# A change to a kernel

A Trainium2 kernel in raw Bass. Each change is traced through the code before it is run; then its result is given, and at the end why.

## The inputs

From the reference program:

~~~python
D_MODEL = 1024
BATCH = 1
SEQ = 1024
DEPTH = 1
PLE_DIM = 256
BRANCH_WIDTH = D_MODEL // 2
HEAD_DIM = 128
RET_HEADS = BRANCH_WIDTH // HEAD_DIM
GDN_HEADS = BRANCH_WIDTH // HEAD_DIM
LRU_WIDTH = BRANCH_WIDTH
LRU_BLOCKS = 8
LRU_C = 8.0
CONV_WIDTH = 4
CHUNK = 64
N_BRANCHES = 3
ROPE_BASE = 10000.0
N_EXPERTS = 64
TOP_K = 8
N_GROUPS = 8
TOPK_GROUPS = 4
EXPERT_FF = 256
SHARED_FF = 256
ROUTED_SCALE = 2.5
MOE_BLOCK = 256
LN_EPS = 1e-5
DN_ALPHA = (2 * DEPTH) ** 0.25
DN_BETA = (8 * DEPTH) ** -0.25
IN_SPLITS = (BRANCH_WIDTH, BRANCH_WIDTH, BRANCH_WIDTH, BRANCH_WIDTH,
             3 * BRANCH_WIDTH, BRANCH_WIDTH, GDN_HEADS, GDN_HEADS,
             LRU_WIDTH, LRU_WIDTH,
             N_BRANCHES * D_MODEL)
D_IN = sum(IN_SPLITS)
kernel_name = 'hybrid_ret_gdn_rglru_moe_deepnorm'
~~~

The reference program's inputs, by name, type and shape:

~~~text
x: float32 [1, 1024, 1024]
p: float32 [1, 1, 1024, 256]
ln_in_g: float32 [1024]
ln_in_b: float32 [1024]
w_in: float32 [1, 1024, 8200]
b_in: float32 [1, 8200]
ret_norm_g: float32 [1, 512]
ret_norm_b: float32 [1, 512]
gdn_conv_w: float32 [1, 4, 1536]
gdn_a_log: float32 [1, 4]
gdn_dt_bias: float32 [1, 4]
gdn_norm_g: float32 [1, 128]
lru_conv_w: float32 [1, 4, 512]
lru_conv_b: float32 [1, 512]
lru_w_r: float32 [1, 8, 64, 64]
lru_b_r: float32 [1, 512]
lru_w_i: float32 [1, 8, 64, 64]
lru_b_i: float32 [1, 512]
lru_lambda: float32 [1, 512]
w_branch: float32 [1, 3, 512, 1024]
w_out: float32 [1, 1024, 1024]
ln1_g: float32 [1, 1024]
ln1_b: float32 [1, 1024]
router_w: float32 [1, 1024, 64]
router_b: float32 [1, 64]
exp_w_gu: float32 [1, 64, 1024, 512]
exp_w_down: float32 [1, 64, 256, 1024]
sh_w_gu: float32 [1, 1024, 512]
sh_w_down: float32 [1, 256, 1024]
ple_w_e: float32 [1, 256, 1024]
ple_w_g: float32 [1, 1024, 1024]
ple_b_g: float32 [1, 1024]
ln2_g: float32 [1, 1024]
ln2_b: float32 [1, 1024]
~~~

## The kernel

This version passes the check below. Parts that the changes do not touch are left out, as marked.

~~~python
import math
from contextlib import ExitStack
import numpy as np
import concourse.bass as bass
from concourse import mybir
F32 = mybir.dt.float32
I32 = mybir.dt.int32
ALU = mybir.AluOpType
ACT = mybir.ActivationFunctionType
AX = mybir.AxisListType
P = 128
SEQ = 1024
D = 1024
NT = SEQ // P
KD = D // P
# ... lines 16 to 18 left out
HALF = 512
# ... lines 20 to 23 left out
RING = 5
PADR = 2 * P
QD = D // 4
QC = QD // 32
# ... lines 28 to 32 left out
LEVELS = 7
# ... lines 34 to 54 left out
CONSTS = {}
# ... lines 56 to 69 left out
def _const_plan():
    at = 0
    for name, n in (("ident", P), ("upper", P), ("level", LEVELS * P), ("rmask", H * P), ("rqdec", H * P),
                    ("rkdec", H), ("cos", NT * 64), ("sin", NT * 64),
                    ("ranks", NE), ("caps", NE), ("quad", 1)):
        CONSTS[name] = (at, n)
# ... lines 76 to 79 left out
def constant_table():
    out = np.zeros((P, N_CONSTS), np.float32)
    def put(name, a):
        at, n = CONSTS[name]
# ... lines 84 to 88 left out
    level = np.zeros((P, LEVELS, P))
    for s in range(LEVELS):
        b = 1 << s
        level[:, s, :] = (row // (2 * b) == col // (2 * b)) & ((col // b) % 2 == 1) & ((row // b) % 2 == 0)
    put("level", level)
# ... lines 94 to 108 left out
    put("ranks", np.broadcast_to(PLACES, (P, NE)))
# ... lines 110 to 112 left out
def chained(eng, sem, start=0):
    n = [start]
    def link(ins):
        n[0] += 1
        ins.then_inc(sem, 1)
        eng.wait_ge(sem, n[0])
    return link
ARENA = 53000
def build(nc, a, out):
    ctx = ExitStack()
    with ctx:
        stage_sems = []
        def sem(name):
            stage_sems.append(nc.alloc_semaphore(name=name))
            return stage_sems[-1]
        def end_stage():
            nc.all_engine_barrier()
            nc.clear_and_free_semaphores(list(stage_sems))
            stage_sems.clear()
            nc.all_engine_barrier()
        A = ctx.enter_context(nc.sbuf_tensor("arena", [P, ARENA], F32))
# ... lines 134 to 139 stand in the diff
        y_d = {n: nc.dram_tensor(f"y_{n}_scratch", (P, CH, SEQ), F32).ap() for n in ("ret", "lru")}
        top = [0]
        def carve(n, at=None):
            at0 = top[0] if at is None else at
            if at is None:
                top[0] += n
            assert at0 + n <= ARENA, (at0, n)
            return A[:, at0:at0 + n]
        cst = carve(N_CONSTS)
        cols = carve(N_COLS)
        def const(name):
            at, n = CONSTS[name]
            return cst[:, at:at + n]
        def col(name, i, n=1):
            at, _ = COLS[name]
            return cols[:, at + i:at + i + n]
        ident = const("ident")
        nhalf = carve(64)
# ... lines 158 to 169 left out
        pads_in = nc.alloc_semaphore(name="pads_in")
# ... lines 171 to 185 left out
        def lay(start, end):
            at = [start]
            def take(n):
                at[0] += n
                assert at[0] <= end, (at[0], end)
# ... lines 191 to 203 left out
        def ln_apply(link, dst, t, mv, rstd, g_row, b_row):
            link(nc.vector.scalar_tensor_tensor(dst[:, t, :], dst[:, t, :], mv[:, t, 0:1], g_row, ALU.subtract, ALU.mult))
            return nc.vector.scalar_tensor_tensor(dst[:, t, :], dst[:, t, :], rstd[:, t:t + 1], b_row, ALU.mult, ALU.add)
        def rstd_tile(pool, rstd, mv, t, stat, done, done0):
            pool.wait_ge(stat, t + 1)
            nc.gpsimd.tensor_scalar(rstd[:, t:t + 1], mv[:, t, 1:2], LN_EPS, None, ALU.add).then_inc(done, 1)
            pool.wait_ge(done, done0 + 2 * t + 1)
            nc.gpsimd.tensor_tensor(rstd[:, t:t + 1], rstd[:, t:t + 1], nhalf[:, 0:1], ALU.pow).then_inc(done, 1)
# ... lines 212 to 220 left out
        zero, pad_id = take(D), take(2 * P)
# ... lines 222 to 224 left out
        qTs, kTs, qTd, sT, on, yt = (carve(W) for _ in range(6))
# ... lines 226 to 229 left out
        assert top[0] <= L_RAW
        a_id, a_gb, a_par, a_x, a_chain = sem("a_ident"), sem("a_gb"), sem("a_params"), [sem(f"a_x{i}") for i in range(4)], sem("a_chain")
        a_zero, a_pad = sem("a_zero"), sem("a_pad")
        a_stat, a_rstd, a_h, a_tp, a_hT = (sem(n) for n in ("a_stat", "a_rstd", "a_h", "a_tp", "a_hT"))
        (r_grp, r_job, r_evD, r_evA, r_chain, r_rot, r_tq, r_tk, r_qT, r_kT, r_qTd, r_sc, r_sT, r_dS, r_S,
         r_o, r_var, r_rstd, r_on, r_to, r_yt, r_y) = (sem("r_" + n) for n in (
# ... lines 236 to 247 left out
            for k in range(KD):
                last = nc.tensor.matmul(PS[:, bank, :], wt[:, k, ct * P:(ct + 1) * P],
                                        hT[:, k, half * HALF:(half + 1) * HALF],
                                        start=(k == 0), stop=(k == KD - 1))
            return last
        with nc.Block() as block:
            @block.sync
            def _(sp):
                xv = a["x"][0].rearrange("(t p) d -> p t d", p=P)
                for i in range(2):
                    sp.dma_start(h[:, 2 * i:2 * i + 2, :], xv[:, 2 * i:2 * i + 2, :]).then_inc(a_x[i], 16)
                sp.dma_start(ring[0], w_cols(R_GROUPS[0], W)).then_inc(r_w[0], 16)
                for i in range(2, 4):
                    sp.dma_start(h[:, 2 * i:2 * i + 2, :], xv[:, 2 * i:2 * i + 2, :]).then_inc(a_x[i], 16)
                sp.dma_start(bias3, row("b_in", 0, 3 * W)).then_inc(r_par, 16)
                sp.dma_start(ring[1], w_cols(R_GROUPS[1], W)).then_inc(r_w[1], 16)
                for i in range(2):
                    sp.dma_start(pad_id[:, i * P:(i + 1) * P], row("pad_id", 0, P)).then_inc(a_pad, 16)
                sp.wait_ge(a_zero, 1)
# ... lines 267 to 272 stand in the diff
                sp.dma_start(slot_d.rearrange("(b p) a -> b (p a)", p=2 * P), pad_id[0:NBLK // 2, :]).then_inc(pads_in, 16)
                sp.wait_ge(a_h, NT)
                sp.dma_start(h_d, h).then_inc(h_saved, 16)
                for g in range(2, 6):
                    sp.wait_ge(r_grp, g - 1)
                    sp.dma_start(ring[g % 2], w_cols(R_GROUPS[g], W)).then_inc(r_w[g % 2], 16)
                sp.wait_ge(r_job, 40)
                sp.dma_start(g_ring[0], w_cols(G_GROUPS[0], W)).then_inc(g_w[0], 16)
                sp.wait_ge(r_y, NT)
                sp.dma_start(y_d["ret"], yr).then_inc(ret_saved, 16)
            @block.tensor
            def _(pe):
                def freed(job):
                    if job < 0:
                        return
                    if job < 24:
                        pe.wait_ge(r_evD, job + 1)
                    else:
                        pe.wait_ge(r_evA, job - 23)
# ... lines 292 to 375 left out
                    lru_quarter(t, 3)
                    pe.wait_ge(r_on, t + 1)
                    if t:
                        pe.wait_ge(r_yt, t)
                    for hh in range(H):
                        hs = slice(hh * P, (hh + 1) * P)
                        last = nc.tensor.transpose(PS[:, 7, hs], on[:, hs], ident)
                    last.then_inc(r_to, 1)
            @block.scalar
            def _(act):
                act.dma_start(ident, a["consts"][:, 0:P]).then_inc(a_id, 16)
                act.dma_start(g_row, row("ln_in_g", 0, D)).then_inc(a_gb, 16)
                act.dma_start(b_row, row("ln_in_b", 0, D)).then_inc(a_gb, 16)
                act.dma_start(cst[:, P:N_CONSTS], a["consts"][:, P:N_CONSTS]).then_inc(a_par, 16)
                act.dma_start(cols, a["cols"]).then_inc(a_par, 16)
                for i in range(2 * NT):
                    t, j = i // 2, i % 2
                    act.wait_ge(a_tp, i + 1)
# ... lines 394 to 400 stand in the diff
                    act.wait_ge(r_job, job + 1)
                    if g == 4:
                        if j == 0:
                            act.wait_ge(h_saved, 16)
                        nc.scalar.activation(raw_l[:, j // 2, 3 + half:3 + half + HALF], PS[:, job % 2, :],
                                             ACT.Identity, bias=col("b_lx", j // 2)).then_inc(r_evA, 1)
                    else:
                        nc.scalar.activation(yl[:, j // 2, half:half + HALF], PS[:, job % 2, :],
                                             ACT.Gelu_apprx_tanh, bias=col("b_lg", j // 2)).then_inc(r_evA, 1)
                for j in range(8):
                    act.wait_ge(r_job, 24 + j + 1)
                    nc.scalar.activation(yr[:, j // 2, (j % 2) * HALF:(j % 2 + 1) * HALF], PS[:, j % 2, :], ACT.Silu,
                                         bias=col("b_rg", j // 2)).then_inc(r_evA, 1)
                def turned(t):
                    act.wait_ge(r_tq, t + 1)
                    if t:
                        act.wait_ge(r_sc, t)
                        act.wait_ge(r_qTd, t)
                    nc.scalar.activation(qTs, PS[:, 2, :], ACT.Copy).then_inc(r_qT, 1)
                    act.wait_ge(r_tk, t + 1)
                    nc.scalar.activation(kTs, PS[:, 3, :], ACT.Copy).then_inc(r_kT, 1)
# ... lines 422 to 436 left out
            def _(v):
# ... lines 438 to 463 left out
                def rotate(t):
# ... lines 465 to 469 left out
                    for src, dst in ((q3, qr), (k3, kr)):
                        x4 = src[:, t, :].rearrange("p (h f c) -> p h f c", h=H, f=2)
                        d4 = dst.rearrange("p (h f c) -> p h f c", h=H, f=2)
# ... lines 473 to 517 left out
            def _(pool):
# ... lines 519 to 522 left out
                nc.gpsimd.memset(zero, 0.0).then_inc(a_zero, 1)
# ... lines 524 to 555 left out
        assert top[0] == G_RING and R_RING + KD * W <= G_RING
# ... lines 557 to 559 left out
        assert top[0] == G_Y + NT * W
# ... lines 561 to 565 left out
        assert top[0] <= R_RING
# ... lines 567 to 569 left out
        (l_par, l_chain, l_z, l_exp, l_lam, l_xc, l_gate, l_gev, l_mz, l_th, l_a, l_in, l_sq,
         l_y, l_st) = (sem("l_" + n) for n in (
# ... lines 572 to 574 left out
        assert top[0] <= L_YL
        kd = tok3(carve(NT * W, L_YL))
        Pm, nwT, vnew, sq, on = E, eg, kbT, Bt[0], E
# ... lines 578 to 581 left out
        m_wg, m_wb = ([sem(f"m_w{n}{i}") for i in range(2)] for n in "gb")
# ... lines 583 to 590 left out
        top[0] = CONSTS["rmask"][0]
# ... lines 592 to 603 left out
        assert top[0] <= CONSTS["sin"][0] + CONSTS["sin"][1]
        (g_par, g_grp, g_job, g_ev, g_chain, g_cv, g_si, g_sqr, g_rows, g_rowsb, g_small, g_nea, g_bae, g_act, g_ssn, g_rn, g_sm, g_cum,
         g_cume, g_exp, g_fac, g_one) = (sem("g_" + n) for n in (
             "par", "grp", "job", "ev", "chain", "cv", "si", "sqr", "rows", "rows_sb", "small", "nea", "bae", "act", "ssn", "rn", "sm",
             "cum", "cume", "exp", "fac", "one"))
        (p_tk, p_tv, p_gb, p_rb, p_kq, p_kk, p_kbT, p_em, p_eg, p_Ee, p_k, p_v, p_B, p_at, p_qd, p_X0) = (sem("p_" + n) for n in (
            "tk", "tv", "gb", "rb", "kq", "kk", "kbT", "em", "eg", "Ee", "k", "v", "B", "at", "qd", "X0"))
        (i_M, i_P, i_Pc, i_U, i_X, i_T, i_Tc) = (sem("i_" + n) for n in ("mask", "P", "Pc", "U", "X", "T", "Tc"))
        (c_wT, c_wTc, c_vn, c_vnc, c_o, c_dS, c_S, c_sq, c_ss, c_rs, c_on, c_to, c_y) = (sem("c_" + n) for n in (
# ... lines 613 to 622 left out
        with nc.Block() as block:
# ... lines 624 to 849 left out
            def _(act):
# ... lines 851 to 914 left out
                def turned(i):
                    act.wait_ge(i_T, i + 1)
                    dst = X if i < NT else Xt
                    nc.scalar.activation(dst[:, i % NT, :], PS[:, i % 2, :], ACT.Copy).then_inc(i_Tc, 1)
                for t in range(NT):
                    turned(t)
                for i in range(NT, LEVELS * NT + 2):
                    if i < LEVELS * NT:
# ... lines 923 to 927 left out
                        nc.scalar.activation(Pm[i % 2], PS[:, 2 + i % 2, :], ACT.Copy).then_inc(i_Pc, 1)
                    if NT <= i - 2 < (LEVELS - 1) * NT:
                        turned(i - 2)
                def w_rows(t):
# ... lines 932 to 934 left out
                    nc.scalar.activation(nwT[t % 2], PS[:, 2, :], ACT.Copy).then_inc(c_wTc, 1)
                act.wait_ge(p_qd, NT)
                w_rows(0)
                for t in range(NT):
# ... lines 939 to 941 left out
                    nc.scalar.activation(vnew[t % 2], PS[:, 3, :], ACT.Copy).then_inc(c_vnc, 1)
# ... lines 943 to 949 left out
            def _(v):
# ... lines 951 to 993 left out
                def conv(c):
# ... lines 995 to 1000 left out
                    dst = ctmp[c % 2]
                    link(nc.vector.tensor_scalar(dst, raw[:, c, 3:3 + SEQ], tap[3], None, ALU.mult))
                    for j in range(3):
                        ins = nc.vector.scalar_tensor_tensor(dst, raw[:, c, j:j + SEQ], tap[j], dst, ALU.mult, ALU.add)
# ... lines 1005 to 1085 left out
                for i in range(NT, LEVELS * NT):
                    s, t = i // NT, i % NT
                    dst = X if s < LEVELS - 1 else Xt
                    v.wait_ge(i_U, i - NT + 1)
                    nc.vector.tensor_tensor(dst[:, t, :], dst[:, t, :], PS[:, 4 + i % 2, :], ALU.subtract).then_inc(i_X, 1)
# ... lines 1091 to 1121 left out
            def _(pool):
# ... lines 1123 to 1127 left out
                def level_mask(i):
                    s, t = i // NT, i % NT
                    mask = const("level")[:, s * P:(s + 1) * P].unsqueeze(1).broadcast_to([P, H, P])
# ... lines 1131 to 1171 left out
        assert top[0] <= G_RING
        v_sum = carve(HALF, G_RING)
        assert G_RING + HALF <= M_W0
# ... lines 1175 to 1177 left out
        assert G_Y + CH * SEQ <= O_W
        TS = [carve(4 * HALF, O_W + i * 4 * HALF).rearrange("p (k s) -> p k s", k=4) for i in (2, 0, 1, 3)]
        m_y2 = sem("m_y_lru")
        m_y = sem("m_y_ret")
        m_p, m_b, m_act, m_dve, m_t, m_s, m_acc, m_chain = (sem("m_" + n) for n in (
# ... lines 1183 to 1188 left out
        with nc.Block() as block:
# ... lines 1190 to 1244 left out
            def _(act):
                act.dma_start(ys[0], y_d["ret"]).then_inc(m_y, 16)
                act.dma_start(ys[2], y_d["lru"]).then_inc(m_y2, 16)
                for i in range(UNITS):
# ... lines 1249 to 1251 left out
                    nc.scalar.activation(sg[0, 1], PS[:, 7 * i % 4, :], ACT.Copy).then_inc(m_act, 1)
# ... lines 1253 to 1257 left out
            def _(v):
                link = chained(v, m_chain)
                def sums(i, which):
                    w = wm[i % 2]
                    S1, S2, S3, S4 = WS
                    dst, x, y, op = {1: (S1, quarter(w, 1, 0), quarter(w, 1, 1), ALU.add),
# ... lines 1264 to 1270 left out
                    nc.vector.tensor_tensor(dst, x, y, op).then_inc(m_s, 1)
# ... lines 1272 to 1282 left out
                for i in range(UNITS):
                    def add(idx, dst, src):
                        v.wait_ge(m_p, 7 * i + idx + 1)
                        nc.vector.tensor_tensor(dst, src, PS[:, (7 * i + idx) % 4, :], ALU.add).then_inc(m_dve, 1)
# ... lines 1287 to 1300 left out
                    for q, (c, half) in enumerate(BLOCKS):
                        v.wait_ge(m_b, 4 * i + q + 1)
                        v.wait_ge(m_act, 5 * i + 2 + q)
                        dst = mT[:, i // 3 * 2 + c, half * HALF:(half + 1) * HALF]
                        if i % 3 == 0:
                            nc.vector.tensor_tensor(dst, PS[:, 4 + q, :], sg[c, half], ALU.mult).then_inc(m_acc, 1)
                        else:
                            link(nc.vector.tensor_tensor(prod[q % 2], PS[:, 4 + q, :], sg[c, half], ALU.mult))
                            v.wait_ge(m_acc, 4 * (i - 1) + q + 1)
                            nc.vector.tensor_tensor(dst, dst, prod[q % 2], ALU.add).then_inc(m_acc, 1)
# ... lines 1311 to 1328 left out
        E_GU = R2 + 3264
        assert E_GU == R2 + 2 * D + NT * 15 + KD * NE + NE + NT * NG * NG + NT
        sh_gu = take(KD * 2 * FF).rearrange("p (k n) -> p k n", k=KD)
        sh_dn = take(2 * D).rearrange("p (f n) -> p f n", f=2)
        E_ROWS = E_GU + KD * 2 * FF + 2 * D
        G = take(NT * NE)
        sc, sel, rep = (take(NT * NE) for _ in range(3))
        m8 = take(NT * NG * 8)
        gsc, rank, gmask = (take(NT * NG) for _ in range(3))
        cmp_, eqv = (take(NT * NG * NG) for _ in range(2))
        t8 = take(NT * 8)
        den = take(NT)
        strict, ones = take(P), take(P)
        tot, off = (take(NT * NE) for _ in range(2))
        cnt, nblk, spill, one_e, cap_e, base_e = (take(NE) for _ in range(6))
        upto, eq_e, place = take(NE), take(NE), take(NE)
        over = take(NT * NE)
        e_col = take(6)
        slot_f, spill_f = take(P), take(P)
# ... lines 1348 to 1353 stand in the diff
        pt = take(NT * PLE).rearrange("p (t n) -> p t n", t=NT)
        pT = take(2 * SEQ).rearrange("p (f s) -> p f s", f=2)
        bg_row = take(D)
        pg = [carve(HALF, R3 + i * HALF) for i in range(2)]
        GU, DN = KD * 2 * FF, 2 * D
        NS = NE - 1
        gu = [carve(GU, at).rearrange("p (k n) -> p k n", k=KD) for at in (E_GU, base, base + GU, hT_at, hT_at + GU)]
        dn = [carve(DN, at).rearrange("p (f n) -> p f n", f=2) for at in [E_GU + GU] + [AC + i * DN for i in range(RING - 1)]]
        sl, hidT = ([carve(2 * rank_rows(0), R2 + (2 * n + i) * 2 * rank_rows(0)) for i in range(2)] for n in range(2))
        rows_at = lay(E_ROWS, R3)
        xgA = [rows_at(4 * QD) for _ in range(2)]
        xgB = [rows_at(3 * QD) for _ in range(2)]
        gtA, gtB = ([rows_at(NE) for _ in range(2)] for _ in range(2))
        xg_spill, gt_spill, yo_spill = rows_at(D), rows_at(NE), rows_at(D)
        quad_i = rows_at(4 * P).bitcast(I32)
        X_SIZE = KD * 224
        assert 8 * rank_rows(0) <= 2 * D and rank_rows(0) <= 224
        xT = [carve(X_SIZE, R3 + 2048 + i * X_SIZE) for i in range(2)]
        yoA = [carve(D, at) for at in (R3, R2 + 2 * D)]
        yoB = [carve(D, at) for at in (R3 + D, R3 + 2048 + 2 * X_SIZE)]
        assert 2048 + 2 * X_SIZE + D <= 2 * SEQ + NT * PLE + 2 * SEQ + D
        take = lay(R3 + 2 * SEQ + NT * PLE + 2 * SEQ + D, R3_END)
        gateA, gateB = ([take(2)[:, 0:1] for _ in range(2)] for _ in range(2))
        gate_spill = take(2)[:, 0:1]
        i_row, o_row = (take(2).bitcast(I32)[:, 0:1] for _ in range(2))
        acc = h
        n_g, n_b = carve(D, hT_at), carve(D, hT_at + D)
        n_stats = carve(NT * 12, R2 + 2 * D).rearrange("p (t j s) -> p t j s", t=NT, j=2)
        n_mv = carve(NT * 2, R2 + 2 * D + NT * 12).rearrange("p (t s) -> p t s", t=NT)
        n_rs = carve(NT, R2 + 2 * D + NT * 14)
        end_stage()
        o_par, o_h = sem("o_params"), sem("o_h")
        o_job, o_res, o_chain, o_stat, o_rstd, o_n, o_tp, o_hT, o_st = (sem("o_" + n) for n in (
            "job", "res", "chain", "stat", "rstd", "norm", "tp", "hT", "st"))
# ... lines 1388 to 1393 stand in the diff
            sem("f_" + n) for n in ("gu", "sl", "up", "hid", "dn", "acc", "tp", "pT", "pl", "lg", "sg", "pr", "chain", "st",
                                    "slots_in", "slots_quad", "slots_t", "slots_int"))
        x_wg, x_wd = ([sem(f"x_w{n}{i}") for i in range(RING)] for n in "gd")
        x_inA, x_inB = ([sem(f"x_in{n}{i}") for i in range(2)] for n in "AB")
        (x_gate, x_xt, x_xa, x_xv, x_g, x_u, x_sl, x_hid, x_dn, x_ya, x_yv, x_out) = (sem("x_" + n) for n in (
            "gate", "xt", "xa", "xv", "g", "u", "sl", "hid", "dn", "ya", "yv", "out"))
        (s_w, s_idx, s_in, s_gate, s_xt, s_xe, s_gu, s_sl, s_hid, s_dn, s_y, s_out) = (sem("s_" + n) for n in (
# ... lines 1401 to 1409 stand in the diff
        def more(r):
            return place_rows(r) - P
        def groups(r):
            return -(-more(r) // 32)
        def width(r):
            return P + 32 * groups(r)
        def landed(r, second):
            return sum(16 * ((groups(q) if second else 4) + 1) for q in range(r % 2, r + 1, 2) if more(q) or not second)
        def chunks(r):
            return sum(2 if more(q) else 1 for q in range(r))
        def pair(r):
            return 2 * (r % 3)
        def table(eng, ap, i, most):
            return eng.value_load(ap[0:1, bass.ds(i, 1)], min_val=0, max_val=most)
        def n_spills(eng):
            return eng.value_load(spills[0:1, 0:1], min_val=1, max_val=OVB)
        def by_k(ap, n):
            return ap[:, 0:KD * n].rearrange("p (k n) -> p k n", k=KD)
        def by_f(ap, n):
            return ap[:, 0:2 * n].rearrange("p (f n) -> p f n", f=2)
        def bank4(b, n):
            return PS[:, b, 0:4 * n].rearrange("p (k n) -> p k n", k=4)
        def bank2(b, n):
            return PS[:, b, 0:2 * n].rearrange("p (f n) -> p f n", f=2)
        with nc.Block() as block:
            @block.sync
            def _(sp):
                sp.dma_start(h, h_d).then_inc(o_h, 16)
                sp.dma_start(g_row, row("ln1_g", 0, D)).then_inc(o_par, 16)
                sp.dma_start(b_row, row("ln1_b", 0, D)).then_inc(o_par, 16)
                sp.dma_start(wr, a["router_w"].rearrange("(k p) e -> p k e", p=P)).then_inc(e_par, 16)
                sp.dma_start(rb, row("router_b", 0, NE)).then_inc(e_par, 16)
                sp.dma_start(ltg, a["before"].rearrange("(a n) -> a n", a=1).broadcast_to([P, NT * NG * NG])).then_inc(e_par, 16)
# ... lines 1443 to 1454 stand in the diff
                sp.dma_start(gt_d[0:SEQ, :].rearrange("(t p) e -> p t e", p=P),
# ... lines 1456 to 1465 stand in the diff
                        sp.wait_ge(f_dn, 2 * NT)
                    elif r == 1:
                        sp.wait_ge(f_pl, 2 * NT)
                    elif r < RING:
# ... lines 1470 to 1476 stand in the diff
                        sp.wait_ge(x_dn, chunks(r - RING + 1))
                    sp.dma_start(dn[r % RING], dn_v[bass.ds(e, 1)].rearrange("a p f n -> p (a f) n")).then_inc(x_wd[r % RING], 16)
                sp.wait_ge(e_tab, 1)
                weights_in(0)
                for i in range(2):
                    sp.wait_ge(e_slots[i], 8 * NT * TOPK)
                slot_v = slot_d.rearrange("(b p) a -> b (p a)", p=P)
                sp.dma_start(slot_f, slot_v[0:P, :]).then_inc(f_sl2, 16)
                sp.dma_start(spill_f[0:OVB, :], slot_v[P:NBLK, :]).then_inc(f_sl2, 16)
                sp.wait_ge(f_pr, 2 * NT)
                sp.dma_start(acc_d[0:SEQ, :].rearrange("(t p) d -> p t d", p=P), acc).then_inc(f_st, 16)
                for r in range(1, NS):
                    weights_in(r)
                sp.wait_ge(x_u, NS - RING + 1)
                sp.dma_start(n_g, row("ln2_g", 0, D)).then_inc(n_par, 16)
                sp.dma_start(n_b, row("ln2_b", 0, D)).then_inc(n_par, 16)
                sp.wait_ge(x_u, NS - RING + 2)
                sp.wait_ge(x_dn, chunks(NS - RING + 2))
                n = n_spills(sp)
# ... lines 1496 to 1502 stand in the diff
                for i in range(4):
                    sp.dma_start(acc[:, 2 * i:2 * i + 2, :], av[:, 2 * i:2 * i + 2, :]).then_inc(n_in[i], 16)
                ov = out[0].rearrange("(t p) d -> t p d", p=P)
                for t in range(NT):
                    sp.wait_ge(n_out, t + 1)
                    sp.dma_start(ov[t], acc[:, t, :]).then_inc(n_st, 16)
                sp.wait_ge(n_st, 16 * NT)
            @block.tensor
            def _(pe):
                def turn_tile(t):
                    pe.wait_ge(o_n, t + 1)
                    for j in range(2):
                        i = 2 * t + j
                        if i >= 2:
                            pe.wait_ge(o_hT, i - 1)
                        for c in range(4):
                            k = 4 * j + c
                            last = nc.tensor.transpose(PS[:, i % 2, c * P:(c + 1) * P], h[:, t, k * P:(k + 1) * P], ident)
# ... lines 1521 to 1639 left out
                    return last
                def down(weights, hid, lo, n, bank):
                    for j in range(2):
                        for f in range(2):
                            last = nc.tensor.matmul(PS[0:n, bank + j, :], hid[:, f, lo:lo + n], weights[:, f, j * HALF:(j + 1) * HALF],
                                                    start=(f == 0), stop=(f == 1))
                    return last
                def down_two(weights, hid, n, bank):
                    for f in range(2):
                        for j in range(2):
                            last = nc.tensor.matmul(PS[64 * j:64 * j + n, bank, :], hid[:, f, P:P + n], weights[:, f, j * HALF:(j + 1) * HALF],
                                                    start=(f == 0), stop=(f == 1))
                    return last
                def down_four(weights, hid, n, bank):
                    for f in range(2):
                        for j in range(2):
                            at = 64 * j + 32 * f
                            last = nc.tensor.matmul(PS[at:at + n, bank, :], hid[:, f, P:P + n], weights[:, f, j * HALF:(j + 1) * HALF],
                                                    start=True, stop=True, tile_position=(0, at))
# ... lines 1659 to 1665 stand in the diff
                        pe.wait_ge(x_ya, chunks(r - 2))
                        pe.wait_ge(x_yv, chunks(r - 2))
                    x = by_k(xT[r % 2], width(r))
                    gate_up(gu[r % RING], x, n, pair(r), 0).then_inc(x_g, 1)
                    gate_up(gu[r % RING], x, n, pair(r), 1).then_inc(x_u, 1)
                pe.sem_inc(s_dn, 1)
                pe.wait_ge(f_int, 1)
                hidden(0)
                for r in range(NS):
                    n = place_rows(r)
                    if r == 1:
                        pe.wait_ge(f_pr, 2 * NT)
                    if r + 1 < NS:
                        hidden(r + 1)
                    pe.wait_ge(x_hid, r + 1)
                    pe.wait_ge(x_wd[r % RING], 16 * (r // RING) + 16)
                    if r:
                        pe.wait_ge(x_ya, chunks(r - 1) + 1)
                        pe.wait_ge(x_yv, chunks(r - 1) + 1)
                    else:
                        pe.wait_ge(f_pr, 2 * NT)
                    down(dn[r % RING], by_f(hidT[r % 2], n), 0, P, 6).then_inc(x_dn, 1)
                    if more(r) > 64:
                        down(dn[r % RING], by_f(hidT[r % 2], n), P, more(r), pair(r)).then_inc(x_dn, 1)
                    elif more(r) > 32:
                        down_two(dn[r % RING], by_f(hidT[r % 2], n), more(r), pair(r)).then_inc(x_dn, 1)
                    elif more(r):
                        down_four(dn[r % RING], by_f(hidT[r % 2], n), more(r), pair(r)).then_inc(x_dn, 1)
                n = n_spills(pe)
                with pe.Fori(0, n) as j:
# ... lines 1696 to 1700 left out
                        last = nc.tensor.transpose(PS[:, k // 4, (k % 4) * P:(k % 4 + 1) * P], xg_spill[:, k * P:(k + 1) * P], ident)
                    last.then_inc(s_xt, 1)
                    pe.wait_ge(s_w, 32 * j + 32)
                    pe.wait_ge(s_xe, 2 * j + 2)
                    pe.wait_ge(x_hid, NS - 1)
                    pe.wait_ge(x_ya, chunks(NS - 1))
                    pe.wait_ge(x_yv, chunks(NS - 1))
                    gate_up(gu[RING - 1], by_k(xT[1], P), P, 2, 0)
                    gate_up(gu[RING - 1], by_k(xT[1], P), P, 2, 1).then_inc(s_gu, 1)
                    pe.wait_ge(s_hid, j + 1)
                    pe.wait_ge(x_ya, chunks(NS))
                    pe.wait_ge(x_yv, chunks(NS))
                    pe.wait_ge(s_y, 2 * j + 2)
                    down(dn[RING - 1], by_f(hidT[1], P), 0, P, 6).then_inc(s_dn, 1)
            @block.scalar
            def _(act):
                for i in range(2 * NT):
                    t, j = i // 2, i % 2
# ... lines 1719 to 1724 stand in the diff
                    half, f = q // 2, q % 2
                    act.wait_ge(f_gu, 2 * q + 1)
                    nc.scalar.activation(hid[:, f, half * HALF:(half + 1) * HALF], PS[:, 4 + 2 * (q % 2), :], ACT.Silu).then_inc(f_sl, 1)
                    act.wait_ge(f_gu, 2 * q + 2)
                    if q >= 2:
                        act.wait_ge(f_hid, q - 1)
                    nc.scalar.activation(up[q % 2], PS[:, 5 + 2 * (q % 2), :], ACT.Copy).then_inc(f_up, 1)
                for i in range(NT // 2):
                    act.wait_ge(f_tp, i + 1)
                    nc.scalar.activation(pT[:, :, 2 * i * P:(2 * i + 2) * P].rearrange("p f (t s) -> p t f s", t=2),
                                         PS[:, 4 + i % 2, :].rearrange("p (t f s) -> p t f s", t=2, f=2),
                                         ACT.Copy).then_inc(f_pT, 1)
                for q in range(2 * NT):
                    act.wait_ge(f_lg, q + 1)
                    nc.scalar.activation(pg[q % 2], pg[q % 2], ACT.Sigmoid).then_inc(f_sg, 1)
                def y_half(r, out, gate, n, c, bank):
                    act.wait_ge(x_gate, c + 1)
                    if r >= 2:
                        act.wait_ge(x_out, 16 * chunks(r - 1))
                    act.wait_ge(x_dn, c + 1)
                    last = nc.scalar.activation(out[r % 2][0:n, 0:HALF], PS[0:n, bank, :], ACT.Copy, scale=gate[r % 2][0:n, :])
                    if n <= 32:
                        last = nc.scalar.activation(out[r % 2][0:n, HALF:2 * HALF], PS[64:64 + n, bank, :], ACT.Copy,
# ... lines 1748 to 1763 left out
                with act.Fori(0, n) as j:
                    act.wait_ge(s_xt, j + 1)
                    nc.scalar.activation(by_k(xT[1], P)[:, 0:4, :], bank4(0, P), ACT.Copy).then_inc(s_xe, 1)
# ... lines 1767 to 1770 left out
                    nc.scalar.activation(yo_spill[:, 0:HALF], PS[:, 6, :], ACT.Copy, scale=gate_spill).then_inc(s_y, 1)
            @block.vector
            def _(v):
# ... lines 1774 to 1776 left out
                for job in range(2 * NT):
# ... lines 1778 to 1781 left out
                    if j:
                        v.wait_ge(o_res, job + 1)
                        ln_stats(v, link, h, st, mv, t).then_inc(o_stat, 1)
                        if t:
                            v.wait_ge(o_rstd, 2 * t)
                            ln_apply(link, h, t - 1, mv, rstd, g_row, b_row).then_inc(o_n, 1)
                v.wait_ge(o_rstd, 2 * NT)
                ln_apply(link, h, NT - 1, mv, rstd, g_row, b_row).then_inc(o_n, 1)
# ... lines 1790 to 1845 left out
                link(nc.vector.tensor_scalar(place[0:NE, :], const("ranks")[0:NE, :], rank_col, None, ALU.is_equal))
# ... lines 1847 to 1881 left out
                for q in range(2 * NT):
                    t, j = q // 2, q % 2
                    v.wait_ge(f_dn, q + 1)
                    dst = acc[:, t, j * HALF:(j + 1) * HALF]
                    nc.vector.scalar_tensor_tensor(dst, dst, ALPHA, PS[:, 6 + q % 2, :], ALU.mult, ALU.add).then_inc(f_acc, 1)
# ... lines 1887 to 1909 left out
                for q in range(2 * NT):
# ... lines 1911 to 1914 left out
                    dst = acc[:, t, j * HALF:(j + 1) * HALF]
                    nc.vector.tensor_tensor(dst, dst, pg[q % 2], ALU.add).then_inc(f_pr, 1)
# ... lines 1917 to 1925 left out
                def y_half(r, out, gate, n, c, bank):
# ... lines 1927 to 1930 left out
                    if n <= 32:
                        v.wait_ge(x_ya, c + 1)
                        for j in range(2):
                            dst = out[r % 2][0:n, j * HALF:(j + 1) * HALF]
                            last = nc.vector.scalar_tensor_tensor(dst, PS[64 * j + 32:64 * j + 32 + n, bank, :], g, dst,
# ... lines 1936 to 1941 left out
                def gates_in(r):
# ... lines 1943 to 1947 left out
                    nc.vector.tensor_scalar(gateA[r % 2], gtA[r % 2][:, bass.ds(e, 1)], 1.0, None, ALU.mult).then_inc(x_gate, 1)
                    if more(r):
                        v.wait_ge(x_inB[r % 2], landed(r, True))
                        nc.vector.tensor_scalar(gateB[r % 2][0:more(r), :], gtB[r % 2][0:more(r), bass.ds(e, 1)], 1.0, None,
# ... lines 1952 to 1975 left out
                with v.Fori(0, n) as j:
# ... lines 1977 to 1979 left out
                    nc.vector.tensor_scalar(gate_spill, gt_spill[:, bass.ds(e, 1)], 1.0, None, ALU.mult).then_inc(s_gate, 1)
# ... lines 1981 to 1985 left out
                    v.wait_ge(s_gate, j + 1)
                    v.wait_ge(s_dn, j + 2)
                    nc.vector.tensor_scalar(yo_spill[:, HALF:2 * HALF], PS[:, 7, :], gate_spill, None, ALU.mult).then_inc(s_y, 1)
                link = chained(v, n_chain)
                for t in range(NT):
                    v.wait_ge(n_in[t // 2], 16)
                    ln_stats(v, link, acc, n_stats, n_mv, t).then_inc(n_stat, 1)
                v.wait_ge(n_par, 32)
                for t in range(NT):
                    v.wait_ge(n_rstd, 2 * (t + 1))
                    ln_apply(link, acc, t, n_mv, n_rs, n_g, n_b).then_inc(n_out, 1)
            @block.gpsimd
            def _(pool):
                for t in range(NT):
                    rstd_tile(pool, rstd, mv, t, o_stat, o_rstd, 0)
                for q in range(4):
                    half, f = q // 2, q % 2
                    hs = hid[:, f, half * HALF:(half + 1) * HALF]
# ... lines 2004 to 2010 stand in the diff
                        i = t * TOPK + k
                        if i >= 2:
                            pool.wait_ge(e_slots[i % 2], 16 * (i // 2))
                        nc.gpsimd.indirect_dma_start(
                            out=slot_d, out_offset=bass.IndirectOffsetOnAxis(ap=pos_i[:, i:i + 1], axis=0),
                            in_=tok_id[:, t:t + 1], in_offset=None).then_inc(e_slots[i % 2], 16)
                def gather(rows, table, at, n, done):
                    nc.gpsimd.indirect_dma_start(
                        out=rows[0:n, :], out_offset=None, in_=table,
                        in_offset=bass.IndirectOffsetOnAxis(ap=at, axis=0)).then_inc(done, 16)
                def gather_place(r):
                    block, i = 2 * PLACES[r], r % 2
                    for g in range(4):
                        gather(xgA[i][:, g * QD:(g + 1) * QD], hq_d, quad_i[:, g * P + block:g * P + block + 1], P, x_inA[i])
                    gather(gtA[i], gt_d, slot_i[:, block:block + 1], P, x_inA[i])
                    if more(r):
                        for g in range(groups(r)):
                            gather(xgB[i][:, g * QD:(g + 1) * QD], hq_d, quad_i[:, g * P + block + 1:g * P + block + 2], P, x_inB[i])
                        gather(gtB[i], gt_d, slot_i[0:more(r), block + 1:block + 2], more(r), x_inB[i])
                def add_rows(rows, block, n):
                    nc.gpsimd.indirect_dma_start(
                        out=acc_d, out_offset=bass.IndirectOffsetOnAxis(ap=slot_i[0:n, block:block + 1], axis=0),
                        in_=rows[0:n, :], in_offset=None, compute_op=ALU.add).then_inc(x_out, 16)
                def add_place(r):
                    c, block = chunks(r), 2 * PLACES[r]
                    if c:
                        pool.wait_ge(x_out, 16 * c)
                    else:
                        pool.wait_ge(f_st, 16)
                    pool.wait_ge(x_ya, c + 1)
                    pool.wait_ge(x_yv, c + 1)
                    add_rows(yoA[r % 2], block, P)
                    if more(r):
                        pool.wait_ge(x_ya, c + 2)
                        pool.wait_ge(x_yv, c + 2)
                        add_rows(yoB[r % 2], block + 1, more(r))
# ... lines 2047 to 2052 stand in the diff
                gather_place(0)
                gather_place(1)
                for r in range(2, NS + 3):
                    if r < NS:
                        pool.wait_ge(x_xt, chunks(r - 1))
                        pool.wait_ge(x_gate, chunks(r - 1))
                        gather_place(r)
                    elif r == NS:
                        gather(xg_spill, hx_d, slot_i[:, 2 * NS:2 * NS + 1], P, s_in)
                        gather(gt_spill, gt_d, slot_i[:, 2 * NS:2 * NS + 1], P, s_in)
                    if 0 <= r - 4 < NS:
                        add_place(r - 4)
                add_place(NS - 1)
                pool.wait_ge(x_out, 16 * chunks(NS))
                n = n_spills(pool)
                with pool.Fori(0, n) as j:
                    pool.wait_ge(s_in, 32 * j + 32)
                    pool.nop(nofuse=True)
                    nc.gpsimd.tensor_copy(o_row, slot_i[:, bass.ds(j + 2 * NS, 1)]).then_inc(s_idx, 1)
                    nc.gpsimd.tensor_copy(i_row, slot_i[:, bass.ds(j + 2 * NS + 1, 1)]).then_inc(s_idx, 1)
# ... lines 2073 to 2076 left out
                    nc.gpsimd.indirect_dma_start(out=xg_spill, out_offset=None, in_=hx_d,
                                                 in_offset=bass.IndirectOffsetOnAxis(ap=i_row, axis=0)).then_inc(s_in, 16)
                    nc.gpsimd.indirect_dma_start(out=gt_spill, out_offset=None, in_=gt_d,
                                                 in_offset=bass.IndirectOffsetOnAxis(ap=i_row, axis=0)).then_inc(s_in, 16)
                    pool.wait_ge(s_y, 2 * j + 4)
                    pool.nop(nofuse=True)
                    nc.gpsimd.indirect_dma_start(out=acc_d, out_offset=bass.IndirectOffsetOnAxis(ap=o_row, axis=0),
# ... lines 2084 to 2120 left out
    before = np.broadcast_to(np.arange(NG)[None, :] < np.arange(NG)[:, None], (NT, NG, NG))
# ... lines 2122 to 2128 left out
def kernel(**inputs):
# ... lines 2130 to 2133 left out
    a = {n: nc.dram_tensor(f"in_{n}", x.shape, F32, kind="ExternalInput").ap() for n, x in arrays.items()}
    out = nc.dram_tensor("out", (1, SEQ, D), F32, kind="ExternalOutput").ap()
# ... lines 2136 to 2138 left out
~~~

## The check

Each version is built for the chip and then run in the instruction-level simulator with its race detector on. The run must end, and the outputs must be finite and agree with the reference within bounds. A version can fail by a data race, a semaphore race, a deadlock, NaN or inf, wrong values, a read of memory that it has not written, or a refusal by the build. The simulator fills memory that was never written with NaN and refuses most reads of bytes that still belong to an earlier tile.

## Change 1, to the kernel above

~~~diff
--- before.py
+++ after.py
@@ -134,6 +134,7 @@
         PS = ctx.enter_context(nc.psum_tensor("banks", [P, 8, 512], F32))
         h_d = nc.dram_tensor("h_scratch", (P, NT, D), F32).ap()
         hx_d = nc.dram_tensor("hx_scratch", (SEQ + PADR, D), F32).ap()
+        hp_d = nc.dram_tensor("hp_scratch", (SEQ + PADR, D), F32).ap()
         gt_d = nc.dram_tensor("gt_scratch", (SEQ + PADR, NE), F32).ap()
         acc_d = nc.dram_tensor("acc_scratch", (SEQ + PADR, D), F32).ap()
         slot_d = nc.dram_tensor("slot_scratch", (NBLK * P, 1), F32).ap()
@@ -267,6 +268,7 @@
                 for i in range(2):
                     pads = slice(SEQ + i * P, SEQ + (i + 1) * P)
                     sp.dma_start(hx_d[pads, :], zero).then_inc(pads_in, 16)
+                    sp.dma_start(hp_d[pads, :], zero).then_inc(pads_in, 16)
                     sp.dma_start(acc_d[pads, :], zero).then_inc(pads_in, 16)
                     sp.dma_start(gt_d[pads, :], zero[:, 0:NE]).then_inc(pads_in, 16)
                 sp.wait_ge(a_zero, 2)
@@ -394,7 +396,7 @@
                     nc.scalar.activation(hT[:, 4 * j:4 * j + 4, t * P:(t + 1) * P],
                                          PS[:, 4 + i % 4, :].rearrange("p (c s) -> p c s", c=4), ACT.Copy).then_inc(a_hT, 1)
                 act.wait_ge(a_par, 32)
-                act.wait_ge(pads_in, 112)
+                act.wait_ge(pads_in, 144)
                 def lru_evacuate(job):
                     g, j = job // 8, job % 8
                     half = (j % 2) * HALF
@@ -1348,6 +1350,8 @@
         slot_q = carve(4 * P, R2 + 2 * D + NT * 15)
         we = carve(2 * D, R2).rearrange("p (f n) -> p f n", f=2)
         up = [carve(HALF, R2 + i * HALF) for i in range(2)]
+        hp = [carve(D, CONSTS["level"][0] + i * D) for i in range(2)]
+        assert CONSTS["level"][0] + 2 * D <= CONSTS["ranks"][0]
         wg = carve(KD * D, base).rearrange("p (j k n) -> p j k n", j=2, k=KD)
         take = lay(R3, R3_END)
         hid = take(2 * SEQ).rearrange("p (f s) -> p f s", f=2)
@@ -1388,6 +1392,7 @@
         e_par, e_lg, e_sc, e_chain, e_g, e_st, e_msk, e_tot, e_cnt, e_rank, e_cap, e_cols, e_rows, e_tab, e_pos = (
             sem("e_" + n) for n in ("par", "logits", "scores", "chain", "gates", "store", "mask", "totals", "count", "rank",
                                     "capacity", "cols", "rows", "tables", "pos"))
+        o_perm, o_sp = sem("o_perm"), [sem(f"o_store_perm{i}") for i in range(2)]
         e_slots = [sem(f"e_slots{i}") for i in range(2)]
         f_w, f_p, f_bg, f_wg, f_we = (sem("f_" + n) for n in ("w", "p", "bg", "wg", "we"))
         f_gu, f_sl, f_up, f_hid, f_dn, f_acc, f_tp, f_pT, f_pl, f_lg, f_sg, f_pr, f_chain, f_st, f_sl2, f_slq, f_stp, f_int = (
@@ -1401,9 +1406,8 @@
             "w", "idx", "in", "gate", "xt", "xe", "gu", "sl", "hid", "dn", "y", "out"))
         n_go, n_par, n_in = sem("n_go"), sem("n_par"), [sem(f"n_in{i}") for i in range(4)]
         n_chain, n_stat, n_rstd, n_out, n_st = (sem("n_" + n) for n in ("chain", "stat", "rstd", "out", "st"))
-        gu_v = a["exp_w_gu"].rearrange("e (q c j) n -> e q j c n", q=4, c=QC)
-        gk_v = a["exp_w_gu"].rearrange("e (k p) n -> e p k n", p=P)
-        hq_d = hx_d.rearrange("s (q c) -> (s q) c", q=4)
+        gu_v = a["exp_w_gu"].rearrange("e (k p) n -> e p k n", p=P)
+        hq_d = hp_d.rearrange("s (q c) -> (s q) c", q=4)
         dn_v = a["exp_w_down"].rearrange("e (f p) n -> e p f n", p=P)
         def v4(ap):
             return ap.rearrange("p (t g e) -> p t g e", t=NT, g=NG)
@@ -1443,12 +1447,19 @@
                 sp.dma_start(tok_id, a["token_id"]).then_inc(e_par, 16)
                 sp.dma_start(sh_gu, a["sh_w_gu"].rearrange("(k p) n -> p k n", p=P)).then_inc(f_w, 16)
                 sp.dma_start(sh_dn, a["sh_w_down"].rearrange("(f p) n -> p f n", p=P)).then_inc(f_w, 16)
+                def permuted_out(t):
+                    sp.wait_ge(o_perm, t + 1)
+                    sp.dma_start(hp_d[t * P:(t + 1) * P, :], hp[t % 2]).then_inc(o_sp[t % 2], 16)
+                for t in range(NT - 2):
+                    permuted_out(t)
                 sp.wait_ge(o_job, 2 * NT)
                 sp.dma_start(pt, a["p"].rearrange("(t p) n -> p t n", p=P)).then_inc(f_p, 16)
                 sp.dma_start(bg_row, row("ple_b_g", 0, D)).then_inc(f_bg, 16)
                 wg_v = a["ple_w_g"].rearrange("(k p) n -> p k n", p=P)
                 for j in range(2):
                     sp.dma_start(wg[:, j, :, :], wg_v[:, :, j * HALF:(j + 1) * HALF]).then_inc(f_wg, 16)
+                permuted_out(NT - 2)
+                permuted_out(NT - 1)
                 sp.wait_ge(o_n, NT)
                 sp.dma_start(hx_d[0:SEQ, :].rearrange("(t p) d -> p t d", p=P), h).then_inc(o_st, 16)
                 sp.wait_ge(e_g, 1)
@@ -1456,10 +1467,6 @@
                              G.rearrange("p (t e) -> p t e", t=NT)).then_inc(e_st, 16)
                 sp.wait_ge(f_hid, 4)
                 sp.dma_start(we, a["ple_w_e"].rearrange("(f p) n -> p f n", p=P)).then_inc(f_we, 16)
-                def gate_up_in(dst, e, done):
-                    for q in range(4):
-                        sp.dma_start(dst[32 * q:32 * (q + 1), :, :],
-                                     gu_v[bass.ds(e, 1), q].rearrange("a j c n -> j (a c) n")).then_inc(done, 16)
                 def weights_in(r):
                     e = table(sp, rank_e, r, NE - 1)
                     if r == 0:
@@ -1470,7 +1477,7 @@
                         sp.wait_ge(f_pl, 4 * NT)
                     else:
                         sp.wait_ge(x_u, r - RING + 1)
-                    gate_up_in(gu[r % RING], e, x_wg[r % RING])
+                    sp.dma_start(gu[r % RING], gu_v[bass.ds(e, 1)].rearrange("a p k n -> p (a k) n")).then_inc(x_wg[r % RING], 16)
                     if 0 < r < RING:
                         sp.wait_ge(f_st, 16)
                     elif r:
@@ -1496,7 +1503,7 @@
                 with sp.Fori(0, n) as j:
                     e = table(sp, spill_e, j, NE - 1)
                     sp.wait_ge(s_dn, j + 1)
-                    sp.dma_start(gu[RING - 1], gk_v[bass.ds(e, 1)].rearrange("a p k n -> p (a k) n")).then_inc(s_w, 16)
+                    sp.dma_start(gu[RING - 1], gu_v[bass.ds(e, 1)].rearrange("a p k n -> p (a k) n")).then_inc(s_w, 16)
                     sp.dma_start(dn[RING - 1], dn_v[bass.ds(e, 1)].rearrange("a p f n -> p (a f) n")).then_inc(s_w, 16)
                 sp.wait_ge(n_go, 1)
                 av = acc_d[0:SEQ, :].rearrange("(t p) d -> p t d", p=P)
@@ -1659,7 +1666,7 @@
                     return last
                 def hidden(r):
                     n = place_rows(r)
-                    pe.wait_ge(x_wg[r % RING], 64 * (r // RING) + 64)
+                    pe.wait_ge(x_wg[r % RING], 16 * (r // RING) + 16)
                     pe.wait_ge(x_xt, chunks(r + 1))
                     if r >= 3:
                         pe.wait_ge(x_hid, r - 2)
@@ -1719,6 +1726,12 @@
                     act.wait_ge(o_tp, i + 1)
                     nc.scalar.activation(hT[:, 4 * j:4 * j + 4, t * P:(t + 1) * P],
                                          PS[:, i % 2, :].rearrange("p (c s) -> p c s", c=4), ACT.Copy).then_inc(o_hT, 1)
+                    if j:
+                        act.wait_ge(o_n, t + 1)
+                        if t >= 2:
+                            act.wait_ge(o_sp[t % 2], 16 * (t // 2))
+                        nc.scalar.activation(hp[t % 2].rearrange("p (q c j) -> p q c j", q=4, c=QC),
+                                             h[:, t, :].rearrange("p (c q j) -> p q c j", q=4, c=QC), ACT.Copy).then_inc(o_perm, 1)
                 act.wait_ge(e_lg, NT)
                 nc.scalar.activation(sc, PS[:, 2, :], ACT.Sigmoid).then_inc(e_sc, 1)
                 for q in range(4):
@@ -2004,7 +2017,7 @@
                     pool.wait_ge(f_sl, q + 1)
                     pool.wait_ge(f_up, q + 1)
                     nc.gpsimd.tensor_tensor(hs, hs, up[q % 2], ALU.mult).then_inc(f_hid, 1)
-                pool.wait_ge(pads_in, 112)
+                pool.wait_ge(pads_in, 144)
                 pool.wait_ge(e_pos, 1)
                 for t in range(NT):
                     for k in range(TOPK):
@@ -2047,6 +2060,8 @@
                 pool.wait_ge(f_sl2, 32)
                 nc.gpsimd.tensor_copy(slot_q.rearrange("p (g q i) -> p g q i", g=4, q=4),
                                       slot_f.rearrange("p (g i) -> p g i", g=4).unsqueeze(2).broadcast_to([P, 4, 4, 32])).then_inc(f_slq, 1)
+                for i in range(2):
+                    pool.wait_ge(o_sp[i], 8 * NT)
                 pool.wait_ge(o_st, 16)
                 pool.wait_ge(e_st, 16)
                 pool.wait_ge(f_int, 1)
~~~

### Trace

1. Hunks in order.
 - `hp_d`: a new DRAM scratch of (1024 + 256, 1024).
 - Pads: two more zero stores into it on `pads_in`. Both full waits on `pads_in` go from 112 to 144.
 - `hp`: two SBUF slots of 1024 words at `CONSTS["level"][0]`.
 - Semaphores: `o_perm`, and `o_sp[0..1]`.
 - `gu_v` takes the `(k p)` layout, `gk_v` goes, and `hq_d` views `hp_d`.
 - SP: `permuted_out(t)` for t = 0..5 before the `o_job` wait, and for 6 and 7 after the `wg` loads. `gate_up_in` (four DMAs) becomes one DMA.
 - PE: the `x_wg` wait goes from 64-steps to 16-steps.
 - ACT: a permuting Copy per tile.
 - Pool: waits on `o_sp` before the gathers.

2. Algebra of the layout. Before, weight row d = 256q + 32c + j went to partition 32q + j, chunk c. Now `"e (k p) n -> e p k n"` puts d = 128k + p at partition p, chunk k. Gathered quarter q of a row supplies partitions 32q + j and chunk c through the unchanged code. So position 256q + 32c + j of the `hp_d` row must hold h at 128c + 32q + j. The Copy writes `"p (q c j) -> p q c j"` from `"p (c q j) -> p q c j"` with q=4, c=QC. QD = 256, QC = 8 = KD, so j is 32. Destination 256q + 32c + j, source 128c + 32q + j: they match. Sample q=1, c=2, j=3: destination 323, source 291 = 2·128 + 35, and partition 35 = 32 + 3, chunk 2. The contraction agrees.

3. Is anything still using the unpermuted data with a permuted partner? Spills gather from `hx_d`, transpose by 128-column blocks into `xT[1]`, and load `gu[RING - 1]` from the `(k p)` view, which now bears the name `gu_v`. Same layout as before. The printed use of `gk_v` is renamed, and `gate_up_in` was called only in `weights_in` among printed lines.

4. Pads. Each trip of `for i in range(2)` issues four stores, so 8, plus the `slot_d` store: 9 · 16 = 144. The old count was 6 + 1 = 7, i.e. 112. Both waits need the full total, so no partial count can be met by a different mix. `zero` is written before by `a_zero`, with `sp.wait_ge(a_zero, 1)` above. Rows 1024..1279 of `hp_d` are covered by the two 128-row slices; padding slots gather zeros. The ACT wait of 144 covers the new readers of `zero` before ACT goes on to its evacuations.

5. Space of `hp`. In the plan: ident 0, upper 128, level 256, rmask 1152, rqdec 1664, rkdec 2176, cos 2180, sin 2692, ranks 3204 (H = 4). The slots cover 256..2303; the assert 2304 <= 3204 holds. Question: does the last stage still read anything there? Printed reads in it are `ident` and `const("ranks")`, outside the range. `level` is read in the earlier delta stage, which closes before the barrier of `end_stage()`. The carves from `top[0] = CONSTS["rmask"][0]` belong to that earlier stage as well. Lines 1311 to 1328, where `slot_i` and `pos_i` may be placed, are left out; no printed line puts them in this range.

6. `hp` slot reuse, by hand. t=0: ACT waits `o_n` 1, copies to slot 0, `o_perm` = 1; SP stores, `o_sp[0]` to 16. t=1: slot 1. t=2: ACT waits `o_sp[0]` >= 16, tile 0 landed. t=5: `o_sp[1]` >= 32, tiles 1 and 3. t=6: `o_sp[0]` >= 48, tiles 0, 2, 4. t=7: `o_sp[1]` >= 48, tiles 1, 3, 5. A slot's next store follows an `o_perm` that followed that slot's full wait, so at most one DMA per semaphore is in flight. The Trainium skill's DMA page warns that two in flight on one semaphore can fill each other's count; here that cannot arise.

7. Can SP and ACT block each other? SP's loop reaches tile 5 before `sp.wait_ge(o_job, 2 * NT)`. ACT at tiles 6 and 7 needs stores of 4 and 5, both issued in that early loop. Tiles 6 and 7's stores sit after the `wg` loads and nothing in the ACT loop waits for them. `o_perm` 6 needs `o_tp` 12 and `o_n` 6; `o_n` comes from DVE after `o_res`, `o_rstd` and `o_job`. Its inputs, `h` and `g_row`/`b_row`, were issued by SP above the loop, as was `wr`. The later items held back (`pt`, `bg_row`, `wg`) serve the PLE part. PE's `turn_tile` waits `o_hT` i − 1, incremented by ACT before the new Copy. Part of PE's order is left out, but no printed wait closes a cycle.

8. Reading `h`. ACT waits `o_n` t + 1, incremented by the second instruction of `ln_apply`, so tile t is final. The next writer is DVE into `acc = h`, after `f_dn`. That depends on the shared expert's `hid`, through Pool's `f_sl` wait; the `f_sl` activations sit behind all eight Copies in ACT's queue, strict FIFO by the skill. There is a second chain: `permuted_out(NT - 1)` makes SP wait `o_perm` 8 before issuing the `hx_d` store, and that store reads `h` too, so DVE's overwrite has to be ordered after `o_st`. The line with DVE's wait is left out. PE's evacuation data and `hp` do not share bytes.

9. Legality of the Copy. Both operands are fp32 SBUF on 128 partitions; destination dims are 4, 8, 32 and the source steps are 32, 128, 1. Three free dims, inside the 4-D operand form, all within the row. The `pT` evacuation uses the same rank.

10. Gathers. Pool waits `o_sp[i]` >= 8 * NT = 64 = four stores of 16, for both slots, before the first `gather_place`, and `pads_in` 144 earlier. `hq_d` row 4s + q keeps its numbering, so `quad_i` stays right. `o_st` is still waited for the spill reads.

11. Weights. The fill for r is one DMA on `x_wg[r % RING]`. r=0: wait 16; r=4: 16; r=5: 32; r=62: 12·16 + 16 = 208, the thirteenth fill of slot 2. The slot is refilled only after `x_u` r − RING + 1, the PE's last read of expert r − 5. The destination [128, 8, 512] equals the spill's form; 8 runs per partition, far under the descriptor limit.

12. Semaphores: three more in the last stage, roughly a hundred there.

13. Weighing: no fault follows from printed lines. The riskiest access is the ACT write into the constant area; the assert bounds it below `ranks`, and the printed last-stage constants lie outside. The read of `hp_d` is closed by `pool.wait_ge(o_sp[i], 8 * NT)`. The forecast is a pass, with leftover doubt over unseen carves in that area.

Verdict before the run: it passes the check (chance of passing: 86 in 100).

### Result

The version passed the check. It also gave the right result on a Trainium2 chip.

## Why change 1 passed

A near version failed with a semaphore race:

~~~text
SemaphoreRace: Activation (I-11735) waits for semaphore $138 o_store_perm >= 16, which can be met by SP (I-6585) (incremented it to 16) and also by SP (I-6587) (incremented it to 32): on hardware the wait may pass after either.
~~~

From that version to this one:

~~~diff
--- before.py
+++ after.py
@@ -1393,5 +1393,5 @@
             sem("e_" + n) for n in ("par", "logits", "scores", "chain", "gates", "store", "mask", "totals", "count", "rank",
                                     "capacity", "cols", "rows", "tables", "pos"))
-        o_perm, o_sp = sem("o_perm"), sem("o_store_perm")
+        o_perm, o_sp = sem("o_perm"), [sem(f"o_store_perm{i}") for i in range(2)]
         e_slots = [sem(f"e_slots{i}") for i in range(2)]
         f_w, f_p, f_bg, f_wg, f_we = (sem("f_" + n) for n in ("w", "p", "bg", "wg", "we"))
@@ -1450,5 +1450,5 @@
                 def permuted_out(t):
                     sp.wait_ge(o_perm, t + 1)
-                    sp.dma_start(hp_d[t * P:(t + 1) * P, :], hp[t % 2]).then_inc(o_sp, 16)
+                    sp.dma_start(hp_d[t * P:(t + 1) * P, :], hp[t % 2]).then_inc(o_sp[t % 2], 16)
                 for t in range(NT - 2):
                     permuted_out(t)
@@ -1730,5 +1730,5 @@
                         act.wait_ge(o_n, t + 1)
                         if t >= 2:
-                            act.wait_ge(o_sp, 16 * (t - 1))
+                            act.wait_ge(o_sp[t % 2], 16 * (t // 2))
                         nc.scalar.activation(hp[t % 2].rearrange("p (q c j) -> p q c j", q=4, c=QC),
                                              h[:, t, :].rearrange("p (c q j) -> p q c j", q=4, c=QC), ACT.Copy).then_inc(o_perm, 1)
@@ -2061,5 +2061,6 @@
                 nc.gpsimd.tensor_copy(slot_q.rearrange("p (g q i) -> p g q i", g=4, q=4),
                                       slot_f.rearrange("p (g i) -> p g i", g=4).unsqueeze(2).broadcast_to([P, 4, 4, 32])).then_inc(f_slq, 1)
-                pool.wait_ge(o_sp, 16 * NT)
+                for i in range(2):
+                    pool.wait_ge(o_sp[i], 8 * NT)
                 pool.wait_ge(o_st, 16)
                 pool.wait_ge(e_st, 16)
~~~

The easiest place to break is reuse of the two `hp` slots: ACT may overwrite `hp[t % 2]` only when the store of tile t − 2 has landed. The passing version waits `act.wait_ge(o_sp[t % 2], 16 * (t // 2))` on a semaphore per slot. At t = 2 that is `o_sp[0]` >= 16, which only tile 0's store can supply: tile 2's store waits `o_perm` 3, incremented by the Copy behind this wait. At t = 7 it is `o_sp[1]` >= 48, stores 1, 3 and 5.

The near version had one semaphore and waited 16 * (t − 1), so 16 at t = 2. Tile 1's store needs only `o_perm` 2, so both stores could be in flight. The message names an ACT wait on `o_store_perm` >= 16 that either of two SP increments, to 16 and to 32, can meet; likely these are tiles 0 and 1.

The message gives the rule. The Trainium skill's DMA page gives the chip's reason: engines finish independently, so a later DMA's early completions fill the count, and each in-flight slot needs its own semaphore. The near version on a chip: not run.

Pool's wait for 8 * NT = 64 on each semaphore demands all four stores per slot before the gathers. Permutation and weight layout also agree: both sides pair row 128k + p with partition p, chunk k.

The trace in hindsight. Step 6 decided it: its values 16, 32, 48 and 48 recount correctly, and it stated the one-DMA-per-semaphore argument that the near version violates. Steps 4, 10 and 11 also recount: 9 · 16 = 144, four stores giving 64, and 12 · 16 + 16 = 208. Step 5 left open carves in omitted lines, step 7 part of PE's order, and step 8 DVE's omitted wait before overwriting `h`; the simulator pass settles these for the checked run, and the chip run gave right values.

To carry over. When a change double-buffers a slot behind DMA stores, check whether the reuse wait counts on a semaphore that another slot's store, possibly in flight, also increments; one semaphore per slot, with the next store held behind the wait, closes it.
